# A change to a kernel

A Trainium2 kernel in raw Bass. Each change is traced through the code before it is run; then its result is given, and at the end why.

## The inputs

From the reference program:

~~~python
D_MODEL = 1024
BATCH = 1
SEQ = 512
DEPTH = 1
MEM_LEN = 256
ATT_HEADS = 16
ATT_KV_HEADS = 4
ATT_HEAD_DIM = 64
WINDOW = 128
HG_HEADS = 8
HG_DK = 128
HG_DV = D_MODEL // HG_HEADS
HG_CHUNK = 64
X_HEADS = 4
X_HEAD_DIM = D_MODEL // X_HEADS
N_GROUPS = 4
EXPERTS_PER_GROUP = 8
N_EXPERTS = N_GROUPS * EXPERTS_PER_GROUP
TOP_K = 2
EXPERT_FF = 512
EPS = 1e-6
NEG_BIG = -1e30
F_FLOOR = 1e-30
ATT_Q = ATT_HEADS * ATT_HEAD_DIM
ATT_KV = ATT_KV_HEADS * ATT_HEAD_DIM
HG_K = HG_HEADS * HG_DK
HG_V = HG_HEADS * HG_DV
IN_WIDTHS = (ATT_Q, ATT_KV, ATT_KV, HG_K, HG_K, HG_V, HG_V, D_MODEL, D_MODEL)
P_IN = ATT_Q + 2 * ATT_KV + 2 * HG_K + 2 * HG_V + 2 * D_MODEL
kernel_name = "hybrid_swa_sink_hgrn2_gated_merge_hier_moe"
_drawn_inputs = setup_inputs
def setup_inputs(seed: int = 0) -> dict:
    key = jax.random.key(seed)
    ks = jax.random.split(key, 20)
    n = jax.random.normal
    D = D_MODEL
    return {
        "x": n(ks[0], (BATCH, SEQ, D), jnp.float32),
        "mem": n(ks[1], (BATCH, MEM_LEN, D), jnp.float32),
        "mix_norm": 1.0 + 0.05 * n(ks[2], (DEPTH, D), jnp.float32),
        "w_in": n(ks[3], (DEPTH, D, P_IN), jnp.float32) * D ** -0.5,
        "b_in": 0.02 * n(ks[4], (DEPTH, P_IN), jnp.float32),
        "attn_sinks": 0.5 * n(ks[5], (DEPTH, ATT_HEADS), jnp.float32),
        "hg_lb_logits": 0.5 * n(ks[6], (DEPTH, HG_K), jnp.float32),
        "hg_out_norm": 1.0 + 0.05 * n(ks[7], (DEPTH, HG_DV), jnp.float32),
        "w_out": n(ks[8], (DEPTH, D, D), jnp.float32) * D ** -0.5,
        "cross_norm": 1.0 + 0.05 * n(ks[9], (DEPTH, D), jnp.float32),
        "mem_norm": 1.0 + 0.05 * n(ks[10], (D,), jnp.float32),
        "w_cq": n(ks[11], (DEPTH, D, D), jnp.float32) * D ** -0.5,
        "w_ckv": n(ks[12], (DEPTH, D, 2 * D), jnp.float32) * D ** -0.5,
        "w_co": n(ks[13], (DEPTH, D, D), jnp.float32) * D ** -0.5,
        "ffn_norm": 1.0 + 0.05 * n(ks[14], (DEPTH, D), jnp.float32),
        "w_router": n(ks[15], (DEPTH, D, N_GROUPS + N_EXPERTS), jnp.float32) * D ** -0.5,
        "b_router": 0.01 * n(ks[16], (DEPTH, N_GROUPS + N_EXPERTS), jnp.float32),
        "w_gate_up": n(ks[17], (DEPTH, N_EXPERTS, D, 2 * EXPERT_FF), jnp.float32) * D ** -0.5,
        "w_down": n(ks[18], (DEPTH, N_EXPERTS, EXPERT_FF, D), jnp.float32) * EXPERT_FF ** -0.5,
        "final_norm": 1.0 + 0.05 * n(ks[19], (D,), jnp.float32),
    }
def setup_inputs(seed=0):
    import zlib
    import numpy as np
    out = dict(_drawn_inputs(seed))
    spreads = {}
    factors = {'attn_sinks': 8.0,
     'cross_norm': 3.005,
     'mem_norm': 2.872,
     'ffn_norm': 2.717,
     'b_router': 6.891}
    for name, (base, spread) in spreads.items():
        noise = np.random.default_rng([zlib.crc32(name.encode()), seed]).standard_normal(out[name].shape)
        drawn = base * np.exp(spread * noise) if base else spread * noise
        out[name] = __import__('jax').numpy.asarray(drawn.astype(out[name].dtype))
    for name, factor in factors.items():
        out[name] = (out[name] * factor).astype(out[name].dtype)
    return out
~~~

## The kernel

This version passes the check below. Parts that the changes do not touch are left out, as marked.

~~~python
import numpy as np
import concourse.bass as bass
from concourse import mybir
from concourse.alu_op_type import AluOpType as ALU
# ... lines 5 to 10 stand in the diff
AX = mybir.AxisListType
P = 128
SEQ, D, MEM = 512, 1024, 256
NT, MT, KC = SEQ // P, MEM // P, D // P
HEADS, KVH, HD = 16, 4, 64
NJ = 8
XH, XD = 4, 256
NG, EPG, NE, FF = 4, 8, 32, 512
# ... lines 19 to 23 left out
NB = 7
LEVELS = 7
class Steps:
    def __init__(self, eng, sem, turn=0, per=0):
        self.eng, self.sem, self.base, self.per, self.n = eng, sem, turn * per, per, 0
# ... lines 29 to 36 left out
    def close(self):
        assert self.n == self.per, f"{self.n} steps in a turn, not {self.per}"
# ... lines 39 to 47 left out
def build_kernel(nc, x, mem, mix_norm, w_in, b_in, attn_sinks, hg_lb_logits, hg_out_norm, w_out, cross_norm,
                 mem_norm, w_cq, w_ckv, w_co, ffn_norm, w_router, b_router, w_gate_up, w_down, final_norm, out,
                 stop=None):
    with ExitStack() as whole:
        def sb(name, shape, dt=F32, ctx=whole):
            return ctx.enter_context(nc.sbuf_tensor(name, shape, dt))
        psum = [whole.enter_context(nc.psum_tensor(f"bank{i}", [P, 512], F32)) for i in range(8)]
        ident = sb("ident", [P, P])
        ones = sb("ones", [P, P])
        mean_d = sb("mean_d", [P, P])
        eps = sb("eps", [P, 1])
# ... lines 59 to 62 left out
        router_b = sb("router_b", [P, NG + NE])
        cols = sb("cols", [P, 101])
# ... lines 65 to 74 stand in the diff
            ("weight_1", [P, NT], F32), ("weight_2", [P, NT], F32), ("longest", [1, 1], I32))}
        wgu0 = sb("wgu0", [P, KC, 2 * FF])
        wd0 = sb("wd0", [P, FF // P, D])
        wgu0_flat, wd0_flat = (w[:].rearrange("p k f -> p (k f)") for w in (wgu0, wd0))
        ring7 = wgu0_flat[:, 0:NB * D].rearrange("p (b k f) -> p b k f", k=KC, f=P)
        i_bias = wgu0_flat[:, NB * D:NB * D + D]
        k_dup = wd0_flat[:, 0:KVH * SEQ].rearrange("p (h t) -> p h t", t=SEQ)
        v_kv = wd0_flat[:, KVH * SEQ:KVH * SEQ + NT * KVH * HD].rearrange("p (n f) -> p n f", n=NT)
        chunk_keep, state_keys = (wd0_flat[:, n:n + SEQ] for n in (3 * D, 3 * D + SEQ))
# ... lines 84 to 104 stand in the diff
        block = ctx.enter_context(nc.Block())
        @block.sync
        def _(sp):
            flat = out.rearrange("o s d -> (o s d)").rearrange("(k p t) -> p k t", p=P, t=SEQ)
            sp.dma_start(flat, t[:]).then_inc(dumped, 16)
            sp.wait_ge(dumped, 16)
def dense_sems(nc, ctx, tag):
    def sem(n):
        return ctx.enter_context(nc.semaphore(f"{tag}_{n}"))
    return dict(landed=[sem(f"w_landed{q}") for q in range(4)], mm=sem("block_done"), evac=sem("bank_read"))
def dense_load(sp, S, ring, src, n0, blocks):
    with sp.Fori(0, blocks // 4) as i:
        for q in range(4):
            weights = src(sp, 4 * i + q)
            sp.wait_ge(S["mm"], n0 + 4 * i + q + 1)
            sp.dma_start(ring[:, q], weights).then_inc(S["landed"][q], 16)
def dense_mm(pe, S, ring, banks, act, n0, blocks, width, rows_out=False):
    with pe.Fori(0, blocks // 4) as i:
        for q in range(4):
            pe.wait_ge(S["landed"][q], 16 * (n0 // 4) + 16 * i + 16)
            pe.wait_ge(S["evac"], n0 + 4 * i + q + 1)
# ... lines 126 to 134 left out
            mm.then_inc(S["mm"], 1)
def dense_out(eng, S, n0, blocks, take):
    with eng.Fori(0, blocks // 4) as i:
        for q in range(4):
            eng.wait_ge(S["mm"], n0 + 4 * i + q + 5)
            take(4 * i + q, q).then_inc(S["evac"], 1)
def norm_sems(nc, ctx, tag):
    return {n: ctx.enter_context(nc.semaphore(f"{tag}_{n}")) for n in ("squared", "mean", "rstd0", "steps", "done", "src")}
def norm_act(act, N, src, sq, ln, r, bank, width, eps):
    act.wait_ge(N["src"], 1)
    act.activation(sq[:, :, 0:width], src, ACT.Square).then_inc(N["squared"], 1)
    act.wait_ge(N["mean"], 1)
    act.activation(ln[:, 0:width], bank[:, 0:width], ACT.Ln, bias=eps[:, 0:1]).then_inc(N["squared"], 1)
    act.wait_ge(N["squared"], 2)
    act.activation(r[:, 0:width], ln[:, 0:width], ACT.Exp, scale=-0.5).then_inc(N["rstd0"], 1)
# ... lines 150 to 152 left out
        mm = pe.matmul(bank[:, 0:width], mean_d[:], sq[:, k, 0:width], start=(k == 0), stop=(k == KC - 1))
# ... lines 154 to 159 left out
def norm_dve(dve, N, src, dst, g, ln, r, bank, width, eps):
    dve.wait_ge(N["rstd0"], 1)
    st = Steps(dve, N["steps"])
    newton(dve, st, r[:, 0:width], ln[:, 0:width], bank[:, 0:width], eps[:, 0:1])
    for k in range(KC):
        dve.scalar_tensor_tensor(dst[:, k, 0:width], src[:, k, 0:width], g[:, k:k + 1], r[:, 0:width],
                                 ALU.mult, ALU.mult).then_inc(N["done"], 1)
def setup_phase(nc, psum, v):
    g = v
    with ExitStack() as ctx:
        def sb(name, shape, dt=F32):
# ... lines 171 to 176 stand in the diff
        mem_t = sb("mem_t", [P, KC, MEM])
        sq = sb("sq", [P, KC, SEQ])
        ln = sb("ln", [P, SEQ])
        r = sb("r", [P, SEQ])
        ring = sb("ring", [P, 4, KC, P])
# ... lines 182 to 184 left out
        lb_e = sb("lb_e", [P, NJ])
        lb = sb("lb", [P, NJ])
# ... lines 187 to 198 stand in the diff
        def _(sp):
            sp.dma_start(mem_rows[:], g["mem"][0].rearrange("(n p) d -> p n d", p=P)).then_inc(mem_landed, 16)
# ... lines 201 to 208 stand in the diff
                return small_rows[a:b, :], t.rearrange("(k p) -> k p", p=P)
            loads = [row(0, 60, g["b_in"][0]), row(60, 68, g["mix_norm"][0]), row(68, 76, g["mem_norm"]),
# ... lines 211 to 221 left out
            for k in range(KC):
                act.wait_ge(tr_mem, k + 1)
                act.activation(mem_raw[:, k], psum[k % 4][:, 0:MEM], ACT.Copy).then_inc(mem_got, 1)
            act.wait_ge(const, 8)
            act.wait_ge(mem_got, KC)
            act.activation(sq[:, :, 0:MEM], mem_raw[:], ACT.Square).then_inc(NM["squared"], 1)
            act.wait_ge(NM["mean"], 1)
            act.activation(ln[:, 0:MEM], psum[4][:, 0:MEM], ACT.Ln, bias=g["eps"][:, 0:1]).then_inc(NM["squared"], 1)
            act.wait_ge(NM["squared"], 2)
            act.activation(r[:, 0:MEM], ln[:, 0:MEM], ACT.Exp, scale=-0.5).then_inc(NM["rstd0"], 1)
            for k in range(KC):
                act.wait_ge(tr_x, k + 1)
                act.activation(x_t[:, k], psum[5 + k % 2][:], ACT.Copy).then_inc(x_got, 1)
            act.wait_ge(NM["done"], KC)
            act.wait_ge(x_got, KC)
            act.activation(sq[:], x_t[:], ACT.Square).then_inc(NX["squared"], 1)
            act.wait_ge(NX["mean"], 1)
# ... lines 239 to 244 stand in the diff
            for t, c in ((ident, 0.0), (ones, 1.0), (mean_d, 1.0 / D), (g["eps"], EPS), (g["tri"], 1.0),
# ... lines 246 to 248 left out
            st.did(pool.affine_select(out=ident[:], in_=ident[:], compare_op=ALU.not_equal, fill=1.0, base=0,
# ... lines 250 to 264 left out
            for l in range(LEVELS):
# ... lines 266 to 268 left out
                                          pattern=[[-2 * h, 64 // h], [0, h]], channel_multiplier=1))
# ... lines 270 to 275 stand in the diff
            pe.wait_ge(const, 9)
            pe.wait_ge(small_landed, 16 * n_small)
            pe.transpose(psum[7][:, 0:101], small_rows[:], ident[0:101, 0:101]).then_inc(cols_tr, 1)
# ... lines 279 to 287 left out
            for k in range(KC):
                if k >= 2:
                    pe.wait_ge(x_got, k - 1)
# ... lines 291 to 293 left out
            pe.wait_ge(NM["done"], KC)
# ... lines 295 to 297 left out
            dense_mm(pe, S, ring, psum, mem_t, KC, KC, MEM, rows_out=True)
            pe.wait_ge(NX["done"], KC)
            for q in range(4):
                pe.wait_ge(S["landed"][q], 16 * 5)
                pe.wait_ge(S["evac"], 16 + q + 1)
# ... lines 303 to 311 stand in the diff
        def _(dve):
            dve.sem_inc(S["evac"], 4)
# ... lines 314 to 323 left out
            for c, col in enumerate((C_FH, C_QH, C_OG, C_GA, C_GH)):
                st.did(dve.tensor_scalar(pk[:, :, c], b[:, col // P:col // P + NJ], -1.0, None, ALU.mult))
            for c, col in enumerate((C_QH, C_QA, C_OG)):
                st.did(dve.tensor_copy(pk[:, :, 5 + c], b[:, col // P:col // P + NJ]))
            st.did(dve.tensor_copy(pk[:, :, 8], lb[:]))
            st.did(dve.tensor_scalar(pk[:, :, 9], lb[:], -1.0, 1.0, ALU.mult, ALU.add))
# ... lines 330 to 339 stand in the diff
                for u in range(2):
                    src = slice(u * HD, (u + 1) * HD)
                    for half in range(2):
                        last = dve.tensor_scalar(g["k_dup"][half * HD:(half + 1) * HD, 2 * q + u], psum[q][src, :],
                                                 b[src, C_KA // P + q:C_KA // P + q + 1], None, ALU.add)
                last.then_inc(S["evac"], 1)
            for q in range(2, 4):
                dve.wait_ge(S["mm"], 16 + q + 5)
                c = (q - 2) * P
# ... lines 349 to 355 stand in the diff
        mix = g["mix"]
        with ExitStack() as inner:
            def t2(name, shape=(P, SEQ)):
                return [sb(f"{name}{i}", list(shape), c=inner) for i in range(2)]
            def sem(name):
                return inner.enter_context(nc.semaphore(name))
            ring = g["ring7"]
# ... lines 363 to 378 left out
            tmp = sb("tmp", [P, 2, NT, 64], c=inner)
            sc = sb("sc", [P, 2, NT, 2 * P], c=inner)
            pt = sb("pt", [P, 14, P], c=inner)
            mx, negm, rs, den = (sb(n, [P, 2, NT], c=inner) for n in ("mx", "negm", "rs", "den"))
# ... lines 383 to 388 stand in the diff
            e_used = sem("e_used")
# ... lines 390 to 396 left out
                                               sem("probs_transposed"), sem("probs_rows"), sem("att_out"))
# ... lines 398 to 404 stand in the diff
                bank = (SA, SB_) if n < 2 else (AL0, AL1)
                c = 0 if n == 0 else P if n == 1 else (n - 2) * 2 * P
                return bank[u], c, (P if n == 0 else 2 * P)
            tiles = [(u, n, half) for u in range(2) for n in range(NT) for half in range(2) if n or half]
            tile_no = {t: i for i, t in enumerate(tiles)}
            block = inner.enter_context(nc.Block())
# ... lines 411 to 419 left out
            def _(sp):
                win = g["w_in"][0].rearrange("(k p) f -> p k f", p=P)
                with sp.Fori(0, NJ) as j:
                    for q in range(NB):
                        src = win[:, :, bass.ds(sp.snap(cols[q] + j * P), P)]
# ... lines 425 to 430 stand in the diff
                pe.wait_ge(mv, 1)
                def turn(t, par, m, kv):
# ... lines 433 to 452 stand in the diff
                def level(l, m, mp):
# ... lines 454 to 457 left out
                    bank, c0 = (AL0, AL1)[l // 2 % 2], 256 * (l % 2)
# ... lines 459 to 463 left out
                def transposes(first, last):
                    for i in range(first, last):
                        u, n, half = tiles[i]
                        bank = (SA, SB_)[i // 4 % 2]
# ... lines 468 to 470 left out
                def piece(q, m, mp):
                    if q == 0:
# ... lines 473 to 476 left out
                        for u, n in units:
                            bank, c, w = score_at(u, n)
# ... lines 479 to 483 left out
                        for c in range(NT):
                            cs = slice(c * P, (c + 1) * P)
# ... lines 486 to 514 left out
                    if q == 6:
# ... lines 516 to 526 left out
                        for c in range(NT):
                            cs = slice(c * P, (c + 1) * P)
# ... lines 529 to 536 left out
            def _(act):
                def turn(t, par, m, kv):
                    mp = 1 - par
                    for q in range(NB):
                        if t is not None:
                            bank = psum[q % 2]
# ... lines 543 to 563 left out
                def piece(q, m, mp):
# ... lines 565 to 581 left out
                    if q == 3:
                        act.wait_ge(ke_tr, m + 1)
                        act.activation(ke_t[:].rearrange("p c k -> p (c k)"), MX1[:], ACT.Copy).then_inc(ke_ev, 1)
                        decay(6, m, dd[1])
                        decay(7, m, dd[2])
                    if q in (3, 5):
                        for at in ((0, 1) if q == 3 else (2, 3)):
                            act.wait_ge(ptr, 4 * m + at + 1)
                            w = 4 if at < 3 else 2
                            act.activation(pt[:, 4 * at:4 * at + w].rearrange("p c t -> p (c t)"),
                                           (SA, SB_)[at % 2][:, 0:w * P], ACT.Copy).then_inc(pev, 1)
                    if q == 6:
# ... lines 594 to 596 left out
                        act.activation(rln[:], SA[:], ACT.Ln, bias=eps[:, 0:1]).then_inc(osqd, 1)
                        act.wait_ge(osqd, 3 * m + 2)
# ... lines 599 to 607 stand in the diff
                order = Order(dve)
                def turn(t, par, m, kv):
                    mp = 1 - par
                    if t is not None:
# ... lines 612 to 615 left out
                        dve.tensor_scalar(now[par][:], g["pack"][:, t, :], 1.0, None, ALU.mult).then_inc(cur, 1)
# ... lines 617 to 631 left out
                def proj(q, t, par, st):
                    bank = psum[q % 2]
                    order.wait()
                    if q == 2:
                        dve.wait_ge(blocks, NB + NB * t + q + 1)
# ... lines 637 to 642 left out
                    no = (0, 1, None, None, 2, 3, 4)[q]
                    ex = e[no % 2]
                    dve.wait_ge(exps, 5 * t + no + 1)
# ... lines 646 to 705 left out
                def add(l, m, mst_, n):
                    order.wait()
                    dve.wait_ge(lev, 7 * m + l + n)
                    bank = (AL0, AL1)[l // 2 % 2]
# ... lines 710 to 720 left out
                def piece(q, m, mp, k):
                    order.wait()
                    if q == 0:
# ... lines 724 to 730 left out
                        for i, (u, n) in enumerate(units):
                            bank, c, w = score_at(u, n)
# ... lines 733 to 791 left out
                    if q == 6:
# ... lines 793 to 798 left out
                        newton(dve, k, rms[:], rln[:], SA[:], eps[:, 0:1])
                        k.link(dve.scalar_tensor_tensor(oo[:], MX0[:], g["gn_hg"][:, 0:1], rms[:], ALU.mult, ALU.mult))
                        k.link(dve.tensor_tensor(oo[:], oo[:], gg[mp][:], ALU.mult))
# ... lines 802 to 809 stand in the diff
        def sb(name, shape, dt=F32):
# ... lines 811 to 816 stand in the diff
        o_x = sb("o_x", [P, KC, SEQ])
        ln, r = sb("ln_c", [P, SEQ]), sb("r_c", [P, SEQ])
        sc = [sb(f"sc_c{i}", [P, NT, MEM]) for i in range(2)]
# ... lines 820 to 822 left out
        S = dense_sems(nc, ctx, "c")
        N = [norm_sems(nc, ctx, f"n{i}") for i in range(2)]
# ... lines 825 to 827 left out
        x_steps = sem("x_steps")
# ... lines 829 to 835 stand in the diff
        e_in, eq, oh1, oh2 = (sb(n, [P, NT, EPG]) for n in ("e_in", "eq", "oh1", "oh2"))
# ... lines 837 to 844 left out
        block = ctx.enter_context(nc.Block())
        def cols_of(w):
            v = w[0].rearrange("(k p) f -> p k f", p=P)
            return lambda e, n: v[:, :, bass.ds(e.snap(n * P), P)]
# ... lines 849 to 861 stand in the diff
            pool.iota(rev[:], [[-1, EPG]], base=EPG, channel_multiplier=0,
                      allow_small_or_imprecise_dtypes=True).then_inc(consts, 1)
            pool.iota(e_base[:], [[SLOTS, NE]], base=0, channel_multiplier=0,
                      allow_small_or_imprecise_dtypes=True).then_inc(consts, 1)
            pool.iota(g["token_id"][:], [[P, NT]], base=0, channel_multiplier=1,
                      allow_small_or_imprecise_dtypes=True).then_inc(consts, 1)
        def head_scores(pe, h):
            if h >= 2:
                pe.wait_ge(exped, NT * (h - 1))
            for t in range(NT):
                bank = psum[2 * (h % 2) + t // 2]
# ... lines 873 to 877 left out
        def _(pe):
            pe.sem_inc(S["mm"], 4)
            dense_mm(pe, S, ring, psum, mix, 0, KC, SEQ)
            norm_pe(pe, N[0], sq, g["mean_d"], psum[4], SEQ)
# ... lines 882 to 887 stand in the diff
                    head_scores(pe, h + 1)
# ... lines 889 to 907 left out
            pe.wait_ge(N[1]["done"], KC)
# ... lines 909 to 914 left out
            pe.wait_ge(S["evac"], 4 + 3 * KC)
            for half in range(2):
                for t in range(NT):
                    for i, src in enumerate((h_t, x_t)):
                        no = half * NT + t
                        if no >= 2:
                            pe.wait_ge((back_got, back_got_v)[i], no - 1)
# ... lines 922 to 932 left out
            pe.transpose(psum[7][0:1, 0:P], longest_f[:], ident[:]).then_inc(maxrow_got, 1)
        @block.scalar
        def _(act):
            def norm(i, ready):
                n = N[i]
                act.wait_ge(S["evac"], ready)
                act.activation(sq[:], x_t[:], ACT.Square).then_inc(n["squared"], 1)
                act.wait_ge(n["mean"], 1)
                act.activation(ln[:], psum[4][:], ACT.Ln, bias=eps[:, 0:1]).then_inc(n["squared"], 1)
                act.wait_ge(n["squared"], 2)
                act.activation(r[:], ln[:], ACT.Exp, scale=-0.5).then_inc(n["rstd0"], 1)
            norm(0, 4 + KC)
            for h in range(XH):
# ... lines 946 to 948 left out
                for t in range(NT):
                    bank = psum[2 * (h % 2) + t // 2]
# ... lines 951 to 953 left out
                for m in range(MT):
# ... lines 955 to 957 left out
                    act.activation(pt[h % 2][:, m], psum[4 + m][:], ACT.Copy).then_inc(rows, 1)
            norm(1, 4 + 3 * KC)
# ... lines 960 to 966 stand in the diff
                    act.activation(gp[:], gp[:], ACT.Exp).then_inc(r_exp, 1)
                if no == 5:
                    act.wait_ge(rt, ROUTE_EXP[1])
                    act.activation(t1[:], t1[:], ACT.Exp).then_inc(r_exp, 1)
# ... lines 971 to 976 stand in the diff
            norm_dve(dve, N[0], x_t, h_t, g["g_cross"], ln, r, psum[4], SEQ, eps)
            dense_out(dve, S, KC, KC, lambda n, q: dve.tensor_scalar(q_x[:, n, :], psum[q][:], 1.0, None, ALU.mult))
# ... lines 979 to 1001 left out
            dve.wait_ge(consts, 2)
# ... lines 1003 to 1011 left out
            def take_x(n):
                for _ in range(n):
                    no = back_no[0]
                    half, t = divmod(no, NT)
                    dve.wait_ge(back, 2 * no + 2)
                    dve.tensor_copy(g["x_rows"][:, t, 512 * half:512 * half + 512], psum[2 + no % 2][:]).then_inc(
# ... lines 1018 to 1073 left out
            k.link(dve.tensor_scalar(R["at_slot"][:], pr, -far, None, ALU.add))
            dve.tensor_reduce(longest_f[:], R["at_slot"][:], AX.XY, ALU.max).then_inc(maxrow, 1)
# ... lines 1076 to 1083 stand in the diff
        eng.dma_start(wgu[:, k:k + 4], half.rearrange("o p k f -> (o p) k f")).then_inc(
            g["weights_landed"]["gate_up"][q], 16)
def load_down(eng, g, e, q, wd):
    whole = g["w_down"][0].rearrange("e (k p) f -> e p k f", p=P)[bass.ds(e, 1)]
    eng.dma_start(wd[:], whole.rearrange("o p k f -> (o p) k f")).then_inc(g["weights_landed"]["down"][q], 16)
def expert_phase(nc, psum, g):
    ident, h_dram = g["ident"], g["h_dram"]
    R = g["routing"]
    y_dram = nc.dram_tensor("expert_out", (NE * SEQ, D), F32, kind="Internal").ap()
    FC = FF // P
    with ExitStack() as ctx:
        def sb(name, shape, dt=F32, c=ctx):
            return c.enter_context(nc.sbuf_tensor(name, shape, dt))
        def sem(name, c=ctx):
            return c.enter_context(nc.semaphore(name))
# ... lines 1099 to 1139 left out
        with ExitStack() as inner:
# ... lines 1141 to 1147 left out
            stored, fetched = s2("y_stored"), s2("rows_fetched")
            block = inner.enter_context(nc.Block())
# ... lines 1150 to 1154 left out
            def over_experts(eng, turn):
# ... lines 1156 to 1158 left out
                with eng.Fori(2, PAIRS - 1) as i:
                    for q in range(2):
                        turn(i, q, 2 * i + q)
                for q in range(2):
# ... lines 1163 to 1168 stand in the diff
                load_gate_up(sp, g, 2, 0, wgu[0])
                def turn(i, q, e):
                    after(sp, gu_mm, e)
                    load_gate_up(sp, g, e + 1, 1 - q, wgu[1 - q])
                    after(sp, dn_mm, e - 1)
                    load_down(sp, g, e, q, wd[q])
                with sp.Fori(1, PAIRS - 1) as i:
                    for q in range(2):
                        turn(i, q, 2 * i + q)
                turn(PAIRS - 1, 0, NE - 2)
                sp.wait_ge(dn_mm, NE - 2)
                load_down(sp, g, NE - 1, 1, wd[1])
            @block.tensor
            def _(pe):
                def numbers(e, q, next_rows=None):
                    if next_rows is not None:
                        pe.wait_ge(fetched[1 - q], next_rows)
# ... lines 1186 to 1190 left out
                pe.wait_ge(fetched[0], 16)
# ... lines 1192 to 1197 left out
                def turn(i, q, e):
# ... lines 1199 to 1202 left out
                    ends = isinstance(e, int) and e >= NE - 2
# ... lines 1204 to 1206 left out
                    elif e == NE - 2:
                        pe.wait_ge(fetched[1], rows_landed)
# ... lines 1209 to 1215 left out
            def _(pool):
                pool.memset(carrier[:], 0.0).then_inc(pool_went, 1)
                def rows(i, q, e):
                    after(pool, copied, e + 1)
                    after(pool, turned, e - 1)
                    pool.wait_ge(pool_went, e + 1)
                    carry(pool).then_inc(pool_went, 1)
                    fetch(pool, q).then_inc(fetched[q], 16)
                over_experts(pool, rows)
            @block.scalar
            def _(act):
# ... lines 1227 to 1253 left out
            def _(dve):
# ... lines 1255 to 1283 left out
def overflow_pass(nc, psum, g, v):
    R = g["routing"]
# ... lines 1286 to 1291 left out
    with ExitStack() as ctx:
        picked, numbered, copied, turned, got, gu_mm, ex, hid, dn_mm, y_got, pool_went = (v[n] for n in (
            "picked", "numbered", "copied", "turned", "gath_got", "gu_mm", "ex", "hid", "dn_mm", "y_got", "pool_went"))
        fetched, stored, landed = v["fetched"][0], v["stored"][0], {n: w[0] for n, w in g["weights_landed"].items()}
        used = ctx.enter_context(nc.semaphore("over_steps"))
        HALF = NE // 2
        block = ctx.enter_context(nc.Block())
# ... lines 1299 to 1306 left out
        def _(sp):
            def turn(p, e, n):
                sp.wait_ge(stored, 16 * (n + HALF))
                load_gate_up(sp, g, e, 0, wgu)
                load_down(sp, g, e, 0, wd)
            turns(sp, turn)
        @block.tensor
        def _(pe):
            def turn(p, e, n):
                pe.wait_ge(picked, n + NE + 1)
                number(pe, 0, I).then_inc(numbered, 1)
                pe.wait_ge(fetched, 16 * (n + HALF) + 16)
                pe.matmul(I[:, 1:2], g["ident"][:], g["ident"][:, 0:1], start=True, stop=True)
                turn_rows(pe, 0, G).then_inc(turned, 1)
                pe.wait_ge(got, n + NE + 1)
                pe.wait_ge(landed["gate_up"], 32 * (n + HALF) + 32)
                gate_up(pe, 0, U, range(KC)).then_inc(gu_mm, 1)
                pe.wait_ge(hid, n + NE + 1)
                pe.wait_ge(landed["down"], 16 * (n + HALF) + 16)
                down(pe, 0, Y).then_inc(dn_mm, 1)
            turns(pe, turn)
        @block.gpsimd
        def _(pool):
            def turn(p, e, n):
                pool.wait_ge(copied, n + NE + 1)
                pool.wait_ge(pool_went, n + NE + 1)
                carry(pool).then_inc(pool_went, 1)
                fetch(pool, 0).then_inc(fetched, 16)
            turns(pool, turn)
        @block.scalar
        def _(act):
            def turn(p, e, n):
                act.wait_ge(turned, n + NE + 1)
                act.activation(xg[:].rearrange("p k s -> p (k s)"), G[:], ACT.Copy).then_inc(got, 1)
                act.wait_ge(gu_mm, n + NE + 1)
                act.activation(ee[:].rearrange("p f s -> p (f s)"), U[:, 0:FC * SLOTS], ACT.Exp,
                               scale=-1.0).then_inc(ex, 1)
                act.wait_ge(dn_mm, n + NE + 1)
                for i in range(2):
                    act.activation(yy[:, i * 512:(i + 1) * 512], Y[i][0:SLOTS, :], ACT.Copy).then_inc(y_got, 1)
                dst = y_dram[bass.ds(act.snap((n + NE) * SLOTS), SLOTS), :]
                act.wait_ge(y_got, 2 * (n + NE) + 2)
                act.dma_start(dst, yy[:]).then_inc(stored, 16)
                act.wait_ge(stored, 16 * (n + HALF) + 16)
            turns(act, turn)
        @block.vector
        def _(dve):
            def turn(p, e, n):
                st = Steps(dve, used, n, 5)
                dve.wait_ge(stored, 16 * (n + HALF))
                st.link(dve.tensor_scalar(at_pass[:, 0], g["slot_row"][:, 0:NE], 0.0, None, ALU.mult))
                st.link(dve.tensor_tensor(at_pass[:], R["at_slot"][:], g["pass_first"][:, :, bass.ds(p, 1)].broadcast_to(
                    [P, NT, NE]), ALU.subtract))
                pick(dve, e, 0, at_pass).then_inc(picked, 1)
                dve.wait_ge(numbered, n + NE + 1)
                dve.tensor_scalar(listed[:], I[0:SLOTS, 0:1], 1.0, None, ALU.mult).then_inc(copied, 1)
                gate, up = (U[:, c * 256:c * 256 + 256].rearrange("p (f s) -> p f s", s=SLOTS) for c in (0, 1))
                dve.wait_ge(ex, n + NE + 1)
                st.link(dve.tensor_scalar(ee[:], ee[:], BIG, 1.0, ALU.min, ALU.add))
                st.link(dve.reciprocal(ee[:], ee[:]))
                st.link(dve.tensor_tensor(hh[:], gate, ee[:], ALU.mult))
                st.close()
                dve.tensor_tensor(hh[:], hh[:], up, ALU.mult).then_inc(hid, 1)
# ... lines 1370 to 1376 stand in the diff
        def sem(name):
            return ctx.enter_context(nc.semaphore(name))
        y1, y2 = sb("y1", [P, NT, D]), sb("y2", [P, NT, D])
        final_g = sb("final_g", [P, D])
# ... lines 1381 to 1383 left out
        g_landed, summed, sq_done, steps, done, stored = (
            sem(n) for n in ("g_landed", "summed", "sq_done", "fin_steps", "fin_done", "out_stored"))
        block = ctx.enter_context(nc.Block())
        @block.gpsimd
        def _(pool):
            def rows_of(table):
                for t in range(NT):
                    for y, row in ((y1, R["row_1"]), (y2, R["row_2"])):
                        pool.indirect_dma_start(out=y[:, t, :], out_offset=None, in_=table,
                                                in_offset=bass.IndirectOffsetOnAxis(ap=row[:, t:t + 1], axis=0)
                                                ).then_inc(got[t], 16)
            longest = pool.value_load(R["longest"][0:1, 0:1], min_val=0, max_val=SEQ - 1)
            with pool.If(longest >= SLOTS):
                rows_of(y_dram[:, :])
            with pool.Else():
                rows_of(y_dram[0:NE * SLOTS, :])
        @block.sync
        def _(sp):
            sp.dma_start(final_g[:], g["final_norm"].partition_broadcast(P)).then_inc(g_landed, 16)
            for t in range(NT):
                sp.wait_ge(done, t + 1)
                sp.dma_start(g["out"][0].rearrange("(n p) d -> n p d", p=P)[t], y2[:, t]).then_inc(stored, 16)
            sp.wait_ge(stored, 16 * NT)
        @block.vector
        def _(dve):
            k = Steps(dve, steps)
            dve.wait_ge(g_landed, 16)
            def total(t):
                dve.wait_ge(got[t], 32)
                k.did(dve.tensor_scalar(y1[:, t], y1[:, t], R["weight_1"][:, t:t + 1], None, ALU.mult))
                k.sync()
                k.link(dve.scalar_tensor_tensor(y1[:, t], y2[:, t], R["weight_2"][:, t:t + 1], y1[:, t], ALU.mult,
                                                ALU.add))
                dve.tensor_tensor(x_rows[:, t], x_rows[:, t], y1[:, t], ALU.add).then_inc(summed, 1)
            def scaled(t):
                dve.wait_ge(sq_done, 3 * t + 3)
                c = slice(t, t + 1)
                newton(dve, k, rf[:, c], af[:, c], ss[:, c], eps[:, 0:1])
                dve.scalar_tensor_tensor(y2[:, t], x_rows[:, t], rf[:, c], final_g[:], ALU.mult,
                                         ALU.mult).then_inc(done, 1)
            for t in range(NT):
                total(t)
                if t:
                    scaled(t - 1)
            scaled(NT - 1)
        @block.scalar
        def _(act):
            for t in range(NT):
                c = slice(t, t + 1)
                act.wait_ge(summed, t + 1)
                if t:
                    act.wait_ge(sq_done, 3 * t)
                act.activation(sqf[:], x_rows[:, t], ACT.Square, scale=D ** -0.5, accum_out=ss[:, c]).then_inc(sq_done, 1)
                act.wait_ge(sq_done, 3 * t + 1)
                act.activation(lnf[:, c], ss[:, c], ACT.Ln, bias=eps[:, 0:1]).then_inc(sq_done, 1)
                act.wait_ge(sq_done, 3 * t + 2)
                act.activation(rf[:, c], lnf[:, c], ACT.Exp, scale=-0.5).then_inc(sq_done, 1)
# ... lines 1441 to 1456 left out
~~~

## The check

Each version is built for the chip and then run in the instruction-level simulator with its race detector on. The run must end, and the outputs must be finite and agree with the reference within bounds. A version can fail by a data race, a semaphore race, a deadlock, NaN or inf, wrong values, a read of memory that it has not written, or a refusal by the build. The simulator fills memory that was never written with NaN and refuses most reads of bytes that still belong to an earlier tile. The race detector takes semaphore waits and drains, with what follows from them, as order. Queue order serves between TensorE's matmuls and transposes, except in the row-tile case below; on another engine it does not order a compute instruction's write after an earlier compute instruction's read, whatever the distance. It also counts as data races, when nothing orders them, two engines on one PSUM bank and 32-partition quadrant, reads included; two matmuls from different row tiles of one tiling mode into one bank and quadrant; and two Pool instructions in which different Q7 cores both read or both write the same 16 partitions, the cores being counted from each operand's start partition. A wait on an engine's compute instruction covers its earlier compute instructions. Most reads of SBUF or PSUM bytes last written under another tensor's name are refused, padding included.

## Change 1, to the kernel above

~~~diff
--- before.py
+++ after.py
@@ -5,6 +5,7 @@
 from contextlib import ExitStack
 F32 = mybir.dt.float32
 F16 = mybir.dt.float16
+F32R = mybir.dt.float32r
 I32 = mybir.dt.int32
 U32 = mybir.dt.uint32
 ACT = mybir.ActivationFunctionType
@@ -65,10 +66,7 @@
         bias_in, g_mix, g_mem, g_cross, g_ffn, lb_in, gn_hg = (
             cols[:, a:b] for a, b in ((0, 60), (60, 68), (68, 76), (76, 84), (84, 92), (92, 100), (100, 101)))
         x_rows = sb("x_rows", [P, NT, D])
-        h_rows = sb("h_rows", [P, NT, D])
         mix = x_rows[:].rearrange("p t d -> p (t d)").rearrange("p (j t) -> p j t", t=SEQ)
-        k_mem = h_rows[:, 0:2].rearrange("p t d -> p (t d)").rearrange("p (k t) -> p k t", t=MEM)
-        v_mem = h_rows[:, 2:4]
         routing = {n: sb(n, shape, dt) for n, shape, dt in (
             ("at_slot", [P, NT, NE], F32),
             ("row_1", [P, NT], U32), ("row_2", [P, NT], U32),
@@ -84,21 +82,24 @@
         weights_landed = {n: [whole.enter_context(nc.semaphore(f"{n}_landed{i}")) for i in range(2)]
                           for n in ("gate_up", "down")}
         h_dram = nc.dram_tensor("h_normed", (SEQ, D), F32, kind="Internal").ap()
+        x_kept = nc.dram_tensor("x_kept", (P, KC, SEQ), F32, kind="Internal").ap()
+        kv_kept = nc.dram_tensor("kv_kept", (P, NT, D), F32, kind="Internal").ap()
         front_scope = ExitStack()
-        x_t = sb("x_t", [P, KC, SEQ], ctx=front_scope)
-        h_t = sb("h_t", [P, KC, SEQ], ctx=front_scope)
         pack = sb("pack", [P, NJ, 12], ctx=front_scope)
         swa_mask = sb("swa_mask", [P, 2 * P], ctx=front_scope)
         level_mask = sb("level_mask", [P, LEVELS, 64], ctx=front_scope)
+        h_hi, h_lo = (sb(n, [P, KC, SEQ], F32R, ctx=front_scope) for n in ("h_hi", "h_lo"))
         setup_phase(nc, psum, locals())
         mixer_phase(nc, psum, locals())
         if stop == "mixer":
             dump(nc, mix, out)
+        front_scope.close()
         if stop != "mixer":
             cross_phase(nc, psum, locals())
-        front_scope.close()
         if stop is None:
             expert_phase(nc, psum, locals())
+def memory_views(kv):
+    return kv[:, 0:2].rearrange("p t d -> p (t d)").rearrange("p (k t) -> p k t", t=MEM), kv[:, 2:4]
 def dump(nc, t, out):
     with ExitStack() as ctx:
         dumped = ctx.enter_context(nc.semaphore("dumped"))
@@ -171,6 +172,9 @@
             return ctx.enter_context(nc.sbuf_tensor(name, shape, dt))
         def sem(name):
             return ctx.enter_context(nc.semaphore(name))
+        x_t = sb("x_first", [P, KC, SEQ])
+        kv_rows = sb("kv_rows", [P, NT, D])
+        k_mem, v_mem = memory_views(kv_rows)
         x_rows = sb("x_in", [P, NT, D])
         mem_rows = sb("mem_rows", [P, MT, D])
         mem_raw = sb("mem_raw", [P, KC, MEM])
@@ -187,12 +191,12 @@
         g_mix, g_mem, lb_in = g["g_mix"], g["g_mem"], g["lb_in"]
         x_landed, mem_landed, small_landed = sem("x_landed"), sem("mem_landed"), sem("small_landed")
         const, cols_tr = sem("const"), sem("cols_transposed")
+        x_spilled, kv_spilled, h_high = sem("x_spilled"), sem("kv_spilled"), sem("h_high")
         tr_x, tr_mem, x_got, mem_got = sem("tr_x"), sem("tr_mem"), sem("x_got"), sem("mem_got")
         lb_exp, lb_steps, k_steps = sem("lb_exp"), sem("lb_steps"), sem("k_steps")
         S = dense_sems(nc, ctx, "kv")
         NM, NX = norm_sems(nc, ctx, "mem"), norm_sems(nc, ctx, "x")
         ident, ones, mean_d = g["ident"], g["ones"], g["mean_d"]
-        x_t, h_t = g["x_t"], g["h_t"]
         n_small = 11
         block = ctx.enter_context(nc.Block())
         @block.sync
@@ -201,8 +205,14 @@
             sp.dma_start(x_rows[:], g["x"][0].rearrange("(n p) d -> p n d", p=P)).then_inc(x_landed, 16)
             ckv = g["w_ckv"][0].rearrange("(k p) f -> p k f", p=P)
             win = g["w_in"][0].rearrange("(k p) f -> p k f", p=P)
+            sp.wait_ge(x_got, KC)
+            sp.dma_start(g["x_kept"], x_t[:]).then_inc(x_spilled, 16)
             dense_load(sp, S, ring, lambda e, n: ckv[:, :, bass.ds(e.snap(n * P), P)], 0, 2 * KC)
             dense_load(sp, S, ring, lambda e, n: win[:, :, bass.ds(e.snap(n * P + C_KA), P)], 16, 4)
+            sp.wait_ge(S["evac"], 4 + 2 * KC)
+            sp.dma_start(g["kv_kept"], kv_rows[:]).then_inc(kv_spilled, 16)
+            sp.wait_ge(x_spilled, 16)
+            sp.wait_ge(kv_spilled, 16)
         @block.scalar
         def _(act):
             def row(a, b, t):
@@ -239,6 +249,9 @@
             act.activation(ln[:], psum[4][:], ACT.Ln, bias=g["eps"][:, 0:1]).then_inc(NX["squared"], 1)
             act.wait_ge(NX["squared"], 2)
             act.activation(r[:], ln[:], ACT.Exp, scale=-0.5).then_inc(NX["rstd0"], 1)
+            for k in range(KC):
+                act.wait_ge(NX["done"], k + 1)
+                act.activation(g["h_hi"][:, k], sq[:, k], ACT.Copy).then_inc(h_high, 1)
         @block.gpsimd
         def _(pool):
             st = Steps(pool, const)
@@ -270,6 +283,9 @@
                 st.sync()
                 st.did(pool.affine_select(out=lm, in_=lm, compare_op=ALU.is_ge, fill=0.0, base=h - 1,
                                           pattern=[[2 * h, 64 // h], [0, h]], channel_multiplier=-1))
+            for k in range(KC):
+                pool.wait_ge(h_high, k + 1)
+                pool.tensor_tensor(g["h_lo"][:, k], sq[:, k], g["h_hi"][:, k].bitcast(F32), ALU.subtract).then_inc(const, 1)
         @block.tensor
         def _(pe):
             pe.sem_inc(S["mm"], 4)
@@ -303,9 +319,9 @@
                 for t in range(1 if q < 2 else NT):
                     for k in range(KC):
                         if q < 2:
-                            mm = pe.matmul(psum[q][:], ring[:, q, k], h_t[:, k], start=(k == 0), stop=(k == KC - 1))
+                            mm = pe.matmul(psum[q][:], ring[:, q, k], sq[:, k], start=(k == 0), stop=(k == KC - 1))
                         else:
-                            mm = pe.matmul(psum[q][:, t * P:(t + 1) * P], h_t[:, k, t * P:(t + 1) * P], ring[:, q, k],
+                            mm = pe.matmul(psum[q][:, t * P:(t + 1) * P], sq[:, k, t * P:(t + 1) * P], ring[:, q, k],
                                            start=(k == 0), stop=(k == KC - 1))
                 mm.then_inc(S["mm"], 1)
         @block.vector
@@ -330,10 +346,10 @@
             st.did(dve.tensor_copy(pk[:, :, 10:12], sinks[:].rearrange("p (j u) -> p j u", u=2)))
             norm_dve(dve, NM, mem_raw, mem_t, g_mem, ln, r, psum[4], MEM, g["eps"])
             dense_out(dve, S, 0, KC, lambda n, q: dve.tensor_scalar(
-                g["k_mem"][:, n, :], psum[q][:, 0:MEM], 1.0, None, ALU.mult))
-            norm_dve(dve, NX, x_t, h_t, g_mix, ln, r, psum[4], SEQ, g["eps"])
+                k_mem[:, n, :], psum[q][:, 0:MEM], 1.0, None, ALU.mult))
+            norm_dve(dve, NX, x_t, sq, g_mix, ln, r, psum[4], SEQ, g["eps"])
             dense_out(dve, S, KC, KC, lambda n, q: dve.tensor_scalar(
-                g["v_mem"][:, :, bass.ds(n * P, P)], psum[q][:, 0:MEM].rearrange("p (t f) -> p t f", f=P), 1.0, None,
+                v_mem[:, :, bass.ds(n * P, P)], psum[q][:, 0:MEM].rearrange("p (t f) -> p t f", f=P), 1.0, None,
                 ALU.mult))
             for q in range(2):
                 dve.wait_ge(S["mm"], 16 + q + 5)
@@ -349,7 +365,7 @@
                 dve.tensor_tensor(g["v_kv"][:, :, c:c + P], psum[q][:].rearrange("p (t f) -> p t f", f=P),
                                   v_bias[:, c:c + P].unsqueeze(1).broadcast_to([P, NT, P]), ALU.add).then_inc(S["evac"], 1)
 def mixer_phase(nc, psum, g):
-    h_t, ident, eps = g["h_t"], g["ident"], g["eps"]
+    ident, eps = g["ident"], g["eps"]
     with ExitStack() as ctx:
         def sb(name, shape, dt=F32, c=ctx):
             return c.enter_context(nc.sbuf_tensor(name, shape, dt))
@@ -383,6 +399,9 @@
             osq = ke
             rms, rln, tmp_att, oo = dd
             mean_v = sb("mean_v", [P, P], c=inner)
+            zero = sb("zero", [P, 1], c=inner)
+            h_hi, h_lo = g["h_hi"], g["h_lo"]
+            w_hi, w_lo = (sb(n, [P, 2, KC, P], F32R, c=inner) for n in ("w_hi", "w_lo"))
             landed = [sem(f"win_landed{i}") for i in range(NB)]
             blocks = sem("blocks_done")
             q_ready, v_ready, qa_ready, og_ready = sem("q_ready"), sem("v_ready"), sem("qa_ready"), sem("og_ready")
@@ -398,7 +417,7 @@
             sinke, mst, diag, ost, om, osqd, rst, fin = (sem("sink_exp"), sem("mixer_steps"), sem("diag_mm"),
                                                          sem("hgrn_out"), sem("out_mean"), sem("out_squared"),
                                                          sem("out_rstd"), sem("mixed"))
-            mv = sem("mean_v_set")
+            mv, zeroed, split = sem("mean_v_set"), sem("zeroed"), sem("weights_split")
             SA, SB_, AL0, AL1, MX0, MX1 = psum[2], psum[3], psum[4], psum[5], psum[6], psum[7]
             units = [(u, n) for n in range(NT) for u in range(2)]
             def score_at(u, n):
@@ -425,6 +444,23 @@
                         if q != 3:
                             sp.wait_ge(blocks, NB * j + (4 if q == 2 else q + 1))
                         sp.dma_start(ring[:, q], src).then_inc(landed[q], 16)
+            @block.gpsimd
+            def _(pool):
+                pool.memset(mean_v[:], 1.0 / P).then_inc(mv, 1)
+                pool.memset(zero[:], 0.0).then_inc(zeroed, 1)
+                pool.wait_ge(zeroed, 1)
+                with pool.Fori(0, NJ // 2) as i:
+                    for par in range(2):
+                        for q in range(NB):
+                            n = 2 * NB * i + NB * par + q
+                            pool.wait_ge(landed[q], 32 * i + 16 * par + 16)
+                            pool.wait_ge(blocks, n + NB - 1)
+                            hi = w_hi[:, (par + q) % 2]
+                            pool.tensor_tensor(hi, ring[:, q], zero[:, 0:1].unsqueeze(2).broadcast_to([P, KC, P]),
+                                               ALU.add).then_inc(split, 1)
+                            pool.wait_ge(split, 2 * n + 1)
+                            pool.tensor_tensor(w_lo[:, (par + q) % 2], ring[:, q], hi.bitcast(F32),
+                                               ALU.subtract).then_inc(split, 1)
             @block.tensor
             def _(pe):
                 pe.sem_inc(blocks, NB)
@@ -433,20 +469,22 @@
                     mp = 1 - par
                     for q in range(NB):
                         if t is not None:
-                            pe.wait_ge(landed[q], 16 * t + 16)
+                            pe.wait_ge(split, 2 * NB * t + 2 * q + 2)
                             if q < 2 and not (isinstance(t, int) and t == 0):
                                 pe.wait_ge(exps, 5 * t)
                             if q >= 2:
                                 pe.wait_ge((exps, q_ready, v_ready, qa_ready, og_ready)[q - 2], 5 * t + 1 if q == 2 else t + 1)
                             bank = psum[q % 2]
+                            hi, lo = w_hi[:, (par + q) % 2], w_lo[:, (par + q) % 2]
                             for tt in range(NT if q == 2 else 1):
                                 for k in range(KC):
-                                    if q == 2:
-                                        mm = pe.matmul(bank[:, tt * P:(tt + 1) * P], h_t[:, k, tt * P:(tt + 1) * P],
-                                                       ring[:, q, k], start=(k == 0), stop=(k == KC - 1))
-                                    else:
-                                        mm = pe.matmul(bank[:], ring[:, q, k], h_t[:, k], start=(k == 0),
-                                                       stop=(k == KC - 1))
+                                    for i, (w, h) in enumerate(((hi, h_hi), (hi, h_lo), (lo, h_hi))):
+                                        ends = dict(start=(k == 0 and i == 0), stop=(k == KC - 1 and i == 2))
+                                        if q == 2:
+                                            cs = slice(tt * P, (tt + 1) * P)
+                                            mm = pe.matmul(bank[:, cs], h[:, k, cs], w[:, k], **ends)
+                                        else:
+                                            mm = pe.matmul(bank[:], w[:, k], h[:, k], **ends)
                             mm.then_inc(blocks, 1)
                         if m is not None:
                             piece(q, m, mp)
@@ -599,9 +637,6 @@
                         act.activation(rms[:], rln[:], ACT.Exp, scale=-0.5).then_inc(osqd, 1)
                 turns(act, turn)
             PROJ, MIX = 11, 25
-            @block.gpsimd
-            def _(pool):
-                pool.memset(mean_v[:], 1.0 / P).then_inc(mv, 1)
             @block.vector
             def _(dve):
                 dve.sem_inc(fin, 1)
@@ -802,8 +837,7 @@
                         dve.tensor_tensor(mix[:, m, :], oo[:], tmp_att[:], ALU.add).then_inc(fin, 1)
                 turns(dve, turn)
 def cross_phase(nc, psum, g):
-    x_t, h_t, ident, eps, mix = g["x_t"], g["h_t"], g["ident"], g["eps"], g["mix"]
-    k_mem, v_mem = g["k_mem"], g["v_mem"]
+    ident, eps, mix = g["ident"], g["eps"], g["mix"]
     R = g["routing"]
     NR = NG + NE
     with ExitStack() as ctx:
@@ -811,6 +845,9 @@
             return ctx.enter_context(nc.sbuf_tensor(name, shape, dt))
         def sem(name):
             return ctx.enter_context(nc.semaphore(name))
+        x_t, h_t = sb("x_t", [P, KC, SEQ]), sb("h_t", [P, KC, SEQ])
+        h_rows = sb("h_rows", [P, NT, D])
+        k_mem, v_mem = memory_views(h_rows)
         ring = sb("ring_c", [P, 4, KC, P])
         sq = sb("sq_c", [P, KC, SEQ])
         q_x = sb("q_x", [P, KC, SEQ])
@@ -829,7 +866,7 @@
         logits_mm, rt, r_exp, counts, back, back_got, back_got_v = (
             sem(n) for n in ("logits", "route_steps", "route_exp", "places", "turned_back", "h_taken", "x_taken_back"))
         chosen, maxrow, maxrow_got = sem("chosen"), sem("places_max"), sem("longest_s")
-        consts, h_stored = sem("route_consts"), sem("h_stored")
+        consts, h_stored, x_back, kv_back = sem("route_consts"), sem("h_stored"), sem("x_back"), sem("kv_back")
         lg = sb("lg", [P, NT, NR])
         gp, geq = sb("gp", [P, NT, NG]), sb("geq", [P, NT, NG])
         g1, m1, m2, t1 = (sb(n, [P, NT]) for n in ("g1", "m1", "m2", "t1"))
@@ -849,13 +886,15 @@
         @block.sync
         def _(sp):
             sp.dma_start(w_r[:], g["w_router"][0].rearrange("(k p) f -> p k f", p=P)).then_inc(w_r_landed, 16)
+            sp.dma_start(x_t[:], g["x_kept"]).then_inc(x_back, 16)
+            sp.dma_start(h_rows[:], g["kv_kept"]).then_inc(kv_back, 16)
             for i, w in enumerate((g["w_out"], g["w_cq"], g["w_co"])):
                 dense_load(sp, S, ring, cols_of(w), KC * i, KC)
             load_gate_up(sp, g, 0, 0, g["wgu0"])
             load_down(sp, g, 0, 0, g["wd0"])
             for t in range(NT):
                 sp.wait_ge(back_got, NT + t + 1)
-                sp.dma_start(g["h_dram"][t * P:(t + 1) * P, :], g["h_rows"][:, t]).then_inc(h_stored, 16)
+                sp.dma_start(g["h_dram"][t * P:(t + 1) * P, :], h_rows[:, t]).then_inc(h_stored, 16)
             sp.wait_ge(h_stored, 16 * NT)
         @block.gpsimd
         def _(pool):
@@ -882,6 +921,7 @@
             pe.wait_ge(N[0]["done"], KC)
             dense_mm(pe, S, ring, psum, h_t, KC, KC, SEQ)
             pe.wait_ge(S["evac"], 4 + 2 * KC)
+            pe.wait_ge(kv_back, 16)
             head_scores(pe, 0)
             for h in range(XH):
                 if h + 1 < XH:
@@ -960,7 +1000,7 @@
             for no in range(2 * NT):
                 act.wait_ge(back, 2 * no + 1)
                 half, t = divmod(no, NT)
-                act.activation(g["h_rows"][:, t, 512 * half:512 * half + 512], psum[no % 2][:],
+                act.activation(h_rows[:, t, 512 * half:512 * half + 512], psum[no % 2][:],
                                ACT.Copy).then_inc(back_got, 1)
                 if no == 2:
                     act.wait_ge(rt, ROUTE_EXP[0])
@@ -971,6 +1011,7 @@
         @block.vector
         def _(dve):
             dve.sem_inc(S["evac"], 4)
+            dve.wait_ge(x_back, 16)
             def residual(n, q):
                 return dve.tensor_tensor(x_t[:, n, :], x_t[:, n, :], psum[q][:], ALU.add)
             dense_out(dve, S, 0, KC, residual)
@@ -1076,8 +1117,6 @@
             dve.wait_ge(maxrow_got, 1)
             k.link(dve.tensor_reduce(t1[0:1, 0:1], psum[7][0:1, 0:P], AX.X, ALU.max))
             dve.tensor_copy(R["longest"][:], t1[0:1, 0:1]).then_inc(rt, 1)
-    if g["stop"] == "cross":
-        dump(nc, x_t, g["out"])
 def load_gate_up(eng, g, e, q, wgu):
     for k in (0, 4):
         half = g["w_gate_up"][0].rearrange("e (k p) f -> e p k f", p=P)[bass.ds(e, 1), :, k:k + 4, :]
@@ -1163,6 +1202,8 @@
                     turn(PAIRS - 1, q, NE - 2 + q)
             @block.sync
             def _(sp):
+                for q in range(2):
+                    sp.wait_ge(fetched[q], 16)
                 load_gate_up(sp, g, 1, 1, wgu[1])
                 load_down(sp, g, 1, 1, wd[1])
                 sp.wait_ge(gu_mm, 1)
@@ -1370,7 +1411,7 @@
                 dve.wait_ge(hid, n + NE + 1)
             turns(dve, turn)
 def finish_phase(nc, psum, g, y_dram):
-    x_rows, h_rows, eps, R = g["x_rows"], g["h_rows"], g["eps"], g["routing"]
+    x_rows, h_rows, eps, R = g["x_rows"], h_rows, g["eps"], g["routing"]
     with ExitStack() as ctx:
         def sb(name, shape, dt=F32):
             return ctx.enter_context(nc.sbuf_tensor(name, shape, dt))
~~~

### Trace

1. The hunks, in order.
- `F32R = mybir.dt.float32r` is added.
- `h_rows` (16 KiB per partition) and the `k_mem`/`v_mem` views leave the whole-kernel scope.
- DRAM tensors `x_kept` and `kv_kept` are new. `x_t`, `h_t` leave the front scope, and F32R `h_hi`, `h_lo` join it. `front_scope.close()` moves before the cross phase.
- Setup gains `x_first`, `kv_rows`, semaphores `x_spilled`, `kv_spilled`, `h_high`, two spill DMAs, eight ACT copies and eight Pool subtractions. `sq` replaces `h_t` as normed activation.
- The mixer gains `zero`, `w_hi`, `w_lo`, `zeroed`, `split` and a Pool loop; each projection uses three matmuls per k.
- Cross gets local `x_t`, `h_t`, `h_rows`, and waits `x_back`, `kv_back`. The `stop == "cross"` dump goes.
- The expert SP queue gains two waits on `fetched`.
- `finish_phase` changes its first line to `... = g["x_rows"], h_rows, g["eps"], g["routing"]`.

2. SBUF space during setup. Does the new set of live tensors fit? The Trainium skill's SBUF page gives 224 KiB active less 16 KiB of descriptor scratch, about 208 KiB or 212992 bytes per partition.
Large tensors held outside setup: `x_rows` is 4 x 1024 x 4 = 16384; `wgu0` is 8 x 1024 x 4 = 32768; `wd0` is 4 x 1024 x 4 = 16384; `h_hi` and `h_lo` are 8 x 512 x 4 = 16384 each, 32768 together. Subtotal 98304.
Large tensors inside `setup_phase`: `x_first` 16384, `kv_rows` 16384, `x_in` 16384, `mem_rows` 2 x 1024 x 4 = 8192, `mem_raw` 8192, `mem_t` 8192, `sq` 16384, `ln` 2048, `r` 2048, `ring` 4 x 8 x 128 x 4 = 16384. Subtotal 110592.
Together 208896 bytes, which leaves 4096.

3. The small tensors whose shapes are printed: `ident`, `ones`, `mean_d` 512 each = 1536; `cols` 404; `router_b` 36 x 4 = 144; `at_slot` 4 x 32 x 4 = 512; `pack` 8 x 12 x 4 = 384; `swa_mask` 256 x 4 = 1024; `level_mask` 7 x 64 x 4 = 1792. The sum is 5796 bytes. 208896 + 5796 = 214692, which exceeds 212992 by 1700, before `small_rows`, `v_bias`, `tri` and the other unprinted tensors.
Could two of these share bytes? `x_rows`, `wgu0` and `wd0` enter `whole`; `h_hi`/`h_lo` enter `front_scope`, closed only after the mixer; setup's tensors enter one `ctx`. Nothing is freed in between. The old total had 114688 outside (`x_rows`, `h_rows`, `wgu0`, `wd0`, `x_t`, `h_t`) and 77824 inside, 192512, so there was room. The growth is exactly 16384. The setup allocation fails if the limit is 208 KiB as stated.

4. `finish_phase`: what does `h_rows` on the right name? The line `x_rows, h_rows, eps, R = g["x_rows"], h_rows, g["eps"], g["routing"]` assigns `h_rows`, so Python makes it a local of the function. Its parameters are `nc, psum, g, y_dram`; none is `h_rows`. The right side is evaluated first and reads an unbound local, which raises `UnboundLocalError`. A module-level `h_rows` would not help, since the name is local. The call to `finish_phase` lies in lines left out, but the function writes `out_stored` and `g["out"]`, which nothing else prints when `stop` is None, so it is needed. This fails during construction, with no dependence on schedule.

5. Setup's order. SP waits `x_got` = 8 before the dense loads. Does that starve ACT or PE? ACT reaches `x_got` through `NM["rstd0"]` and `tr_x`; PE's x transposes precede `pe.wait_ge(NM["done"], KC)` and the printed `dense_mm`, so the weights are not needed first. `sq` is read by the mean matmuls; `norm_dve` writes it after `NX["rstd0"]`, which follows `NX["mean"]`. That write is ordered. ACT's copy k waits `NX["done"]` k + 1, Pool waits `h_high` k + 1. The KV spill waits `S["evac"]` = 20 = 4 seeds + 16 blocks; DVE evacuates in order, so both halves are complete.

6. The weight splitter. Is slot (par + q) % 2 free? Block n = 7t + q has parity (par + q) % 2, as t = 2i + par. `blocks` starts at 7, so `pool.wait_ge(blocks, n + NB - 1)` means n - 1 blocks are done, that is 0 to n - 2. For n = 0 it needs 6, n = 2 needs 8 (block 0 done), n = 55 needs 61 (block 53 done). The slot is free each time.
PE waits `split` 14t + 2q + 2: 2 for the first block, 16 for t = 1, q = 0, and 112 for the last. Pool's increments reach 2n + 2, equal to these. Ring reuse waits `blocks`, which follows the split, so the SP load does not overtake Pool's read.
`landed[q]` at 32i + 16par + 16 equals 16t + 16. Pool touches only SBUF operands. `w_lo` subtracts the rounded `hi` behind `pool.wait_ge(split, 2 * n + 1)`. Both matmul operands are float32r.

7. Cross phase reads. DVE waits `x_back` before the residual; PE waits `kv_back` before `head_scores(pe, 0)`. `h_rows` is filled by DMA under its own name before PE reads it, and ACT overwrites it only after the `back` transposes. Router and store reads use local `h_rows`. Each closes.

8. The expert SP waits for `fetched[q]` 16. Pool's initial fetches are in lines left out, so whether they occur without SP cannot be settled; it is moot behind a construction failure.

9. Ranking: the setup allocations come first, over 212992 bytes by at least 1700 from printed shapes. Should the allocator find room, the unbound `h_rows` stops construction later. Both are met before simulation. The forecast is that the kernel is not built.

Verdict before the run: the build refuses it (chance of passing: 3 in 100).

### Result

The version was refused by the build.

~~~text
AssertionError: ran out of SBUF while allocating tensor ring (dt.float32[128, 4, 8, 128]); need 16384B, have 13376B (base=215968, top=229344)
  line 1494, in kernel: build_kernel(nc, *args, out, stop=STOP)
  line 92, in build_kernel: setup_phase(nc, psum, locals())
  line 185, in setup_phase: ring = sb("ring", [P, 4, KC, P])
  line 172, in sb: return ctx.enter_context(nc.sbuf_tensor(name, shape, dt))
~~~

## Trying a fix

Steps 2 and 3 found this: the message stops at `ring`, needing 16384 bytes with 13376 left, 3008 short, after `x_first` and `kv_rows` joined setup. Step 4's unbound `h_rows` waits behind it. Setup can share the buffer of `mem_raw`; `finish_phase` can own its rows, because left-out lines may name them.

~~~diff
--- before.py
+++ after.py
@@ -179,5 +179,5 @@
         mem_rows = sb("mem_rows", [P, MT, D])
         mem_raw = sb("mem_raw", [P, KC, MEM])
-        mem_t = sb("mem_t", [P, KC, MEM])
+        mem_t = mem_raw
         sq = sb("sq", [P, KC, SEQ])
         ln = sb("ln", [P, SEQ])
@@ -1412,5 +1412,5 @@
             turns(dve, turn)
 def finish_phase(nc, psum, g, y_dram):
-    x_rows, h_rows, eps, R = g["x_rows"], h_rows, g["eps"], g["routing"]
+    x_rows, eps, R = g["x_rows"], g["eps"], g["routing"]
     with ExitStack() as ctx:
         def sb(name, shape, dt=F32):
@@ -1419,4 +1419,5 @@
             return ctx.enter_context(nc.semaphore(name))
         y1, y2 = sb("y1", [P, NT, D]), sb("y2", [P, NT, D])
+        h_rows = sb("h_rows_f", [P, NT, D])
         final_g = sb("final_g", [P, D])
         sqf = sb("sqf", [P, D])
~~~

The in-place norm saves 8192 bytes: 5184 remain after `ring`, likely enough for the small tensors. ACT's square of `mem_raw` precedes `rstd0`, on which DVE waits before overwriting it, and PE waits for `done`. The finish buffer costs the 16384 bytes that the whole-kernel scope gave up. Mixer space is the main risk: `w_hi` and `w_lo` take back exactly 16384 bytes and `zero` adds a little. Left-out lines and the untested float32r path leave passing only somewhat likely. Chance of passing: 57 in 100.

The patched version passed the check.

The pass confirms that the smaller setup and the later phases fit and that the in-place norm is ordered for the check; the patched version was not run on a chip. The patch cures both faults and keeps the whole change. `h_rows_f` rests on a guess that left-out lines name `h_rows`, and no run tested it alone. `x_in` could be mended instead, by loading into the outer `x_rows`, which by the printed lines is free until the mixer writes `mix`.

## Why change 1 failed

The rule comes from the message: a tensor must fit between base and top. The SBUF page of the Trainium skill, 224 KiB less 16 KiB of scratch, agrees closely if the scratch lies below base, which is likely. Before the change `x_t`, `h_t` and `h_rows` stood where `x_first`, `kv_rows`, `h_hi` and `h_lo` now stand during setup, so its peak was 16384 bytes lower and `ring` fitted.

The second fault has its own rule: a name assigned in a Python function, unless declared global or nonlocal there, is local to it throughout, so if it is not a parameter, reading it on the right of its first assignment raises `UnboundLocalError`. Before the change that line read `g["h_rows"]`.

On a chip. The build refuses this version, so no program exists and nothing reaches a chip.

On a chip. The build refuses this version, so no program exists and nothing reaches a chip.

The trace in hindsight. The forecast was right, and steps 2 and 3 decided it. Step 3 puts the overflow at 1700 bytes or more; the message shows 3008. With the scratch below base, the 1308 between them is mostly tensors not counted up to `ring`, with any padding, and for a small part limit. The message does not show where the scratch lies, so the 208 KiB limit rested on the page. Against the bare top of 229344 the printed sum alone would not decide.

Step 3's list of the small tensors with printed shapes is incomplete: it omits `eps`, `row_1`, `row_2`, `weight_1`, `weight_2` and `longest`, 72 bytes in all, and setup's `lb_e` and `lb`, 64 bytes more, which stand after `ring`. All of them only add to what setup needs. Step 7 is wrong that router reads use the local `h_rows`: the name is new in `cross_phase`, so unchanged left-out lines cannot be reading it, and the printed uses are the `k_mem`/`v_mem` views, the load from `kv_kept`, ACT's copies and the store. The verdict does not rest on it. Step 4's unbound `h_rows` is a second real fault by Python's rules, not reached because the allocation stopped first; the patched version mends it too. The pass also settles that the expert SP waits left open in step 8, being kept, do not hang in the simulator.

To carry over. When a change adds, enlarges or moves SBUF tensors, add up the peak of each phase in bytes, staging copies included, against 224 KiB less the 16 KiB descriptor scratch.
